# A change to a kernel

A Trainium2 kernel in raw Bass. Each change is traced through the code before it is run; then its result is given, and at the end why.

## The inputs

From the reference program:

~~~python
D_MODEL = 1024
BATCH = 1
SEQ = 512
DEPTH = 1
CHUNK = 64
SGU_BLOCK = 128
D_A = 1024
A_GROUPS = 8
A_GROUP_DIM = D_A // A_GROUPS
D_B = 1024
POOL_WINDOWS = (2, 4, 8, 16)
B_GROUPS = len(POOL_WINDOWS)
B_GROUP_DIM = D_B // B_GROUPS
D_C = 1024
CONV_WIDTH = 3
N_BRANCH = 3
SPLIT_SIZES = (D_A, D_A, D_A, D_B, D_B, D_C, D_C, D_C, D_C, N_BRANCH * D_MODEL)
N_IN = sum(SPLIT_SIZES)
SPLIT_OFFSETS = tuple(int(o) for o in np.cumsum(SPLIT_SIZES)[:-1])
RMS_EPS = 1e-6
LN_EPS = 1e-5
DEPTH_2 = 2
N_EVEN = (DEPTH_2 + 1) // 2
N_ODD = DEPTH_2 // 2
EPS = 1e-6
W_A = 1024
S5_GROUP = 16
S5_GROUPS = W_A // S5_GROUP
S5_STATE = 64
S5_DT_MIN = 1e-3
S5_DT_MAX = 1e-1
W_B = 1024
CONV_K = 31
EV_INNER = W_A + W_B
EV_IN = 2 * W_A + 3 * W_B
GLA_HEADS = 4
GLA_DV = 2048
GLA_DK = GLA_DV // 2
GLA_HK = GLA_DK // GLA_HEADS
GLA_HV = GLA_DV // GLA_HEADS
GLA_LOWRANK = 16
GLA_TAU = 16.0
GLA_CHUNK = 64
OD_IN = 2 * GLA_DK + 2 * GLA_DV + GLA_LOWRANK
_drawn_inputs = setup_inputs
def setup_inputs(seed=0):
    out = dict(first_inputs(seed))
    for name, value in second_inputs(seed + 1).items():
        if name != "x":
            out[name + "_2"] = value
    return out
def setup_inputs(seed=0):
    import zlib
    import numpy as np
    out = dict(_drawn_inputs(seed))
    spreads = {}
    factors = {'sgu_ln_g': 4.017,
     'sgu_ln_b': 8.0,
     'sgu_b': 3.22,
     'pool_b': 8.0,
     'conv_b': 8.0,
     's5_lambda_re_2': 200.0,
     's5_b_glu_2': 8.0,
     'conv_ln_b_2': 3.204,
     's5_lambda_im_2': 28.376,
     's5_log_dt_2': 30.528,
     's5_b_re_2': 38.88,
     's5_b_im_2': 39.656,
     's5_c_re_2': 39.024,
     's5_c_im_2': 38.84}
    for name, (base, spread) in spreads.items():
        noise = np.random.default_rng([zlib.crc32(name.encode()), seed]).standard_normal(out[name].shape)
        drawn = base * np.exp(spread * noise) if base else spread * noise
        out[name] = __import__('jax').numpy.asarray(drawn.astype(out[name].dtype))
    for name, factor in factors.items():
        out[name] = (out[name] * factor).astype(out[name].dtype)
    return out
~~~

## The kernel

This version passes the check below. Parts that the changes do not touch are left out, as marked.

~~~python
from contextlib import ExitStack
import numpy as np
import concourse.bass as bass
from concourse import mybir
F32 = mybir.dt.float32
F32R = mybir.dt.float32r
U32 = mybir.dt.uint32
ALU = mybir.AluOpType
ACT = mybir.ActivationFunctionType
P = 128
SEQ = 512
D = 1024
KT = D // P
TT = SEQ // P
NC = 512
RING = 4
SGU_GROUPS = 8
CHUNK = 64
# ... lines 19 to 33 left out
HV = 512
# ... lines 35 to 50 left out
JOBS = []
def _add(name, chunks=0, side=0, a=0, d=0, lo=None):
# ... lines 53 to 118 left out
def act_after(name, k=0):
    i = NAMES.index(name)
    return _sum(3, i) + (k if k else JOBS[i][3])
def dve_after(name, k=0):
    i = NAMES.index(name)
# ... lines 124 to 128 left out
    return sum(2 if m in PAIRED else 1 for m in range(n % RING, n + 1, RING) if m >= since)
SUM_FROM, SUM_TO = chunks_before("a_in.0"), chunks_before("ev_b.0")
def summed(n):
    return isinstance(n, int) and SUM_FROM <= n < SUM_TO
# ... lines 133 to 140 stand in the diff
    return h * HEAD_CHUNKS + (N_STATIC + 4)
def loaded(h, at, last=False):
    before = 16 * transfers(N_STATIC - RING) + 32
    return h * 80 + before + {V_AT: 16, R_AT: 32, QK_AT: 48 if last else 64, QK_AT + 4: 80}[at]
W_IN = {n: i * D for i, n in enumerate(
    ["a_u", "a_v", "a_z", "b_p", "b_z", "c_h", "c_b", "c_c", "c_z", "g0", "g1", "g2"])}
EV_IN = {n: i * D for i, n in enumerate(["a_in", "a_z2", "b_val", "b_gate", "b_z2"])}
class Order:
    def __init__(self, eng, sem):
        self.eng, self.sem, self.n, self.base = eng, sem, 0, 0
    def inc(self, instruction):
        instruction.then_inc(self.sem, 1)
        self.n += 1
        return self.n
    def wait(self, n=None):
        self.eng.wait_ge(self.sem, self.base + (self.n if n is None else n))
def three_branch_s5_gla_kernel(nc, a, out):
    ctx = ExitStack()
    with ctx:
        def sem(name):
            return ctx.enter_context(nc.semaphore(name))
# ... lines 162 to 173 left out
        def put(name, where, shape, dt=F32, skip=0):
            return nc.alloc_sbuf_tensor_at(name, [P, *shape], dt, offset=at[where] + skip, align_bytes=4)
# ... lines 176 to 178 left out
        HH = put("HH", "HH", [KT, SEQ], F32R)
        HL = put("HL", "HL", [KT, SEQ], F32R)
        YH = put("YH", "YH", [KT, SEQ], F32R)
        YL = put("YL", "YL", [KT, SEQ], F32R)
        ident = put("ident", "ident", [P])
# ... lines 184 to 198 left out
        PW = put("PW", "R6", [4, 2, 256])
        PWH = put("PWH", "R3", [4, 2, 256], F32R, skip=8192)
# ... lines 201 to 224 left out
        STAT = put("STAT", "SMALL", [4, 4], skip=272)
        BNA = put("BNA", "SMALL", [4, 2], skip=336)
        EPS = put("EPS", "SMALL", [2], skip=368)
# ... lines 228 to 240 left out
        XST = put("XST", "SMALL", [10, TT])
# ... lines 242 to 249 left out
        LAM64 = put("LAM64", "R6", [3, PAIRS], skip=4096)
        Q0 = put("Q0", "R6", [2, PAIRS, SEG_CH // 2], skip=4608)
        SEGV = put("SEGV", "R5", [2, 2, PAIRS, SEG])
        FIX = put("FIX", "R6", [2, FB, SEG - 1, SEG_CH - 1], skip=4608)
        PROW0 = put("PROW0", "YL", [D])
        GROW = put("GROW", "YL", [D], skip=4096)
        S = put("S", "YH", [2, PAIRS, NCH])
        YT = put("YT", "R3", [T4, D])
        YO = put("YO", "R2", [TT, D])
        YO2 = put("YO2", "R2", [TT, D])
        QK = put("QK", "R1", [4, SEQ])
        BC = put("BC", "R1", [2, SEQ], skip=8192)
        ET = put("ET", "R1", [2, SEQ], skip=12288)
        LWR = put("LWR", "R4", [KT, LOWRANK], skip=8192)
# ... lines 264 to 271 stand in the diff
        V2 = put("V2", "R5", [TT, HV], F32R)
        RR = put("RR", "R5", [4, SEQ], skip=8192)
        ATS = put("ATS", "R6", [TT, P])
        CMASK = put("CMASK", "R6", [P], skip=2048)
        SMASK = put("SMASK", "R6", [2 * SEQ], skip=2560)
        GU = put("GU", "R6", [P], skip=6656)
        LR = put("LR", "TMP", [SEQ])
        DEC = put("DEC", "TMP", [2, GCH], skip=2048)
        DD = put("DD", "TMP", [2, TT], skip=2112)
        OH = put("OH", "YH", [4, SEQ], F32R)
        OL = put("OL", "YH", [4, SEQ], F32R, skip=8192)
# ... lines 283 to 296 stand in the diff
        d_wt = nc.dram_tensor("d_wt", [P, 2, PAIRS, P], F32, kind="Internal").ap()
        d_g = nc.dram_tensor("d_g", [P, 2, PAIRS, P], F32, kind="Internal").ap()
        d_tm = nc.dram_tensor("d_tm", [P, PAIRS, P], F32, kind="Internal").ap()
        d_x1 = nc.dram_tensor("d_x1", [SEQ, D], F32, kind="Internal").ap()
# ... lines 301 to 332 left out
            "z_cent", "z_sq", "z_norm", "z_act", "ones_in"))
        sq3, std3, x2_done, sq4, std4, xn2 = (sem(n) for n in ("sq3", "std3", "x2_done", "sq4", "std4", "xn2"))
        lw_in, lw_zero, lw_hi, lw_lo, gla_consts = (sem(n) for n in (
            "lw_in", "lw_zero", "lw_hi", "lw_lo", "gla_consts"))
# ... lines 337 to 348 stand in the diff
        ng_in = sem("ng_in")
        x_turned, lr_copied, grow_in = sem("x_turned"), sem("lr_copied"), sem("grow_in")
        v_lo, ats_hi, ats_lo, xs_hi, xs_lo = (sem(n) for n in ("v_lo", "ats_hi", "ats_lo", "xs_hi", "xs_lo"))
# ... lines 352 to 354 left out
        halves_done, y2_half, yg_done = sem("halves_done"), sem("y2_half"), sem("yg_done")
        def col(name, kt, n=1):
# ... lines 357 to 366 left out
        def correction(b, ri, q, slot):
            seg = S[:, :, FB * b:FB * b + FB, :].rearrange("p r g (s j) -> p r g s j", j=SEG_CH)
            shape = [P, FB, SEG - 1, SEG_CH - 1]
            return (FIX[:, slot], seg[:, ri, :, 1:SEG, 0:SEG_CH - 1],
                    TAB[:, q, FB * b:FB * b + FB, 0:SEG_CH - 1].unsqueeze(2).to_broadcast(shape),
                    seg[:, ri ^ q, :, 0:SEG - 1, SEG_CH - 1:SEG_CH].to_broadcast(shape),
                    ALU.subtract if (ri, q) == (0, 1) else ALU.add)
        x_d = tokens(a["x"][0])
        ctx.enter_context(nc.allow_non_contiguous_dma(reason="small S5 tables, loaded once"))
        block = ctx.enter_context(nc.Block())
        A, B = [PS[:, m, :] for m in range(4)], [PS[:, 4 + m, :] for m in range(4)]
        def turned_x2(t, first=4):
            b = first + 2 * (t % 2)
            return PS[:, b:b + 2, :].rearrange("p b (k n) -> p (b k) n", n=P)
        def tile_of(x, t):
            return x[:, :, t * P:(t + 1) * P]
# ... lines 383 to 390 stand in the diff
                for g in range(2):
                    half = slice(64 * g, 64 * g + 64)
                    sp.dma_start(dst[half, :, half], src(half)).then_inc(which, 16)
# ... lines 394 to 408 left out
            def unit(name, src, col0, cols=NC):
                for q in range(4):
                    chunk(chunks_before(name) + q, src[q * 2 * P:(q + 1) * 2 * P, col0:col0 + cols])
            def vg_unit(i):
                unit(f"b_vg.{i}", ev_in, EV_IN["b_val"] + 256 * i, D + 256)
            def section(name, src, col0, rows=D):
                n0 = chunks_before(name + ".0")
# ... lines 416 to 421 left out
                with sp.Fori(0, 2) as u:
                    for q in range(per):
                        slot = q % RING
                        sp.wait_ge(w_lo, u * per + (n0 + q - RING + 1))
# ... lines 426 to 602 left out
        def _(pool):
# ... lines 604 to 639 left out
            LRE, LIM, DTL, DT, RE, IM, K, RED, HALF, EX, SN, SH, LR_, LI_, NR, T1, T2, DEN, REC, F0 = range(20)
# ... lines 641 to 758 left out
            def add_weights(job):
                name, u = job.split(".")
                for q in range(4):
# ... lines 762 to 770 left out
                    pool.dma_start(WL[:, n % RING, :, :],
                                   summands[name][q * 2 * P:(q + 1) * 2 * P, int(u) * NC:int(u) * NC + NC]
# ... lines 773 to 778 left out
            pool.wait_ge(tmp_free, 32)
            seq.inc(pool.memset(CMASK[:, :], 1.0))
            seq.inc(pool.memset(ATS[:, :, :], 0.0))
# ... lines 782 to 787 stand in the diff
            seq.inc(pool.memset(SMASK[:, :].rearrange("p (c t) -> p c t", t=CHUNK)[:, :, 0:1], 0.0))
            seq.wait()
            pool.memset(CMASK[0:CHUNK, CHUNK:P], 0.0).then_inc(gla_consts, 1)
            pool.memset(MJ8[:, 0, 2:3], 0.0).then_inc(y2_add, 8)
            pool.wait_ge(xn2, 4)
            pool.memset(YO2[:, :, :], 0.0).then_inc(y2_zero, 1)
        @block.scalar
        def _(act):
            seq = Order(act, act_seq)
            state = {"chunk": 0, "hi": 0}
# ... lines 798 to 801 left out
            def split(count=4):
                for n in range(state["chunk"], min(state["chunk"] + count, N_STATIC)):
# ... lines 804 to 806 left out
                    act.activation(WH[:, n % RING, :, :], WR[:, n % RING, :, :], ACT.Copy).then_inc(w_hi, 1)
                    if summed(n):
                        act.activation(WL[:, n % RING, :, :], WR[:, n % RING, :, :], ACT.Copy, scale=-1.0).then_inc(w_neg, 1)
                state["chunk"] = min(state["chunk"] + count, N_STATIC)
            def rms_tile(x, t, junk, sq, std):
                act.activation(junk, x, ACT.Square, accum_out=STAT[:, 0, t:t + 1]).then_inc(sq, 1)
                act.wait_ge(sq, t + 1)
                act.activation(STAT[:, 1, t:t + 1], STAT[:, 0, t:t + 1], ACT.Sqrt, scale=1.0 / D, bias=EPS[:, 0:1]).then_inc(std, 1)
            def load_sqrt(i=0):
                act.activation(BNA[:, i, 0:1], EPS[:, 0:1], ACT.Sqrt)
            def turned(job, kt0, vec):
                for m in range(4):
                    act.wait_ge(side_done, side_after(job, m + 1))
                    act.activation(HH[:, kt0 + m, :], bank(job, m), ACT.Copy, scale=col(vec, kt0 + m)).then_inc(h_hi, 1)
            def hsplit(n, j0, count, value):
                for j in range(j0, j0 + count):
                    act.wait_ge(w_loaded[j % RING], value)
                    act.wait_ge(weights_used, n + (j - RING + 1))
                    act.activation(WH[:, j % RING, :, :], WR[:, j % RING, :, :], ACT.Copy).then_inc(w_hi, 1)
# ... lines 826 to 1004 left out
            def square(x, junk, row, t, sums):
                act.activation(junk, x, ACT.Square, accum_out=XST[:, row, t:t + 1]).then_inc(sums, 1)
# ... lines 1007 to 1014 left out
            for t in range(TT):
# ... lines 1016 to 1021 left out
                act.activation(XST[:, 6, t:t + 1], XST[:, 4, t:t + 1], ACT.Identity, scale=RMS_EPS / D,
                               bias=XST[:, 3, t:t + 1]).then_inc(x_left, 1)
# ... lines 1024 to 1027 left out
                act.activation(XST[:, 7, t:t + 1], XST[:, 5, t:t + 1], ACT.Sqrt, scale=1.0 / D,
                               bias=XST[:, 6, t:t + 1]).then_inc(std2, 1)
                act.activation(XST[:, 8, t:t + 1], XST[:, 4, t:t + 1], ACT.Sqrt, scale=1.0 / D,
                               bias=XST[:, 2, t:t + 1]).then_inc(std1, 1)
# ... lines 1032 to 1110 left out
            def z_silu(kts):
                for kt in kts:
                    act.wait_ge(z_norm, kt + 1)
                    act.activation(CP[:, kt, CPAD:], CP[:, kt, CPAD:], ACT.Silu, scale=col("ln_g2", kt),
                                   bias=col("ln_b2", kt)).then_inc(z_act, 1)
# ... lines 1116 to 1170 left out
            def qk_out(n, banks):
                act.wait_ge(weights_used, n)
                for m in range(4):
                    act.activation(QK[:, m, :], banks[m], ACT.Copy).then_inc(qk_copied, 1)
            junk = [ET[:, 0, :], ET[:, 1, :], KX[:, 0, :], KX[:, 1, :]]
            def head(h, last, first=False):
                n = head_base(h)
                seq.base, seq.n = h * HSEQ_ACT, 0
                if first:
# ... lines 1180 to 1183 left out
                    act.wait_ge(lr_out, 1)
                    for r0 in (0, LR_HALF):
                        act.activation(LR[r0:r0 + LR_ONES, :], B[0][r0:r0 + LR_ONES, :], ACT.Copy).then_inc(lr_copied, 1)
                else:
                    hsplit(n, V_AT, 4, loaded(h, V_AT))
                act.wait_ge(g_out, h + 1)
# ... lines 1190 to 1194 left out
                for m in range(2):
                    seq.wait(m + 3)
                    act.activation(ET[:, m, :], ET[:, m, :], ACT.Ln, bias=1.0).then_inc(e_abs, 1)
                act.wait_ge(g_scan, h * 2 + 1)
                act.activation(ET[:, :, :], BC[:, :, :], ACT.Exp, scale=1.0 / GLA_TAU).then_inc(e_q, 1)
                act.activation(DEC[:, :, :], BC[:, :, :].rearrange("p k (c t) -> p k c t", t=CHUNK)[:, :, :, CHUNK - 1],
                               ACT.Exp, scale=1.0 / GLA_TAU).then_inc(dec_in, 1)
# ... lines 1202 to 1207 left out
                act.activation(ET[:, :, :], BC[:, :, :], ACT.Exp, scale=-1.0 / GLA_TAU).then_inc(e_ke, 1)
                if not first:
                    hsplit(n, R_AT + 1, 2, loaded(h, R_AT))
                act.wait_ge(g_scan, h * 2 + 2)
                act.wait_ge(ke_done, h + 1)
                act.activation(ET[:, :, :], KX[:, :, :], ACT.Exp, scale=1.0 / GLA_TAU).then_inc(e_d, 1)
                hsplit(n, R_AT + 3, 1, loaded(h, R_AT))
                if not first:
                    act.wait_ge(weights_used, n + 4)
                    for m in range(4):
                        act.activation(V2[:, m, :], A[m], ACT.Copy).then_inc(v_copied, 1)
                seq.inc(act.activation(STAT[:, 2, 0:1], EPS[:, 0:1], ACT.Silu))
                hsplit(n, QK_AT, 3, loaded(h, QK_AT, last))
                act.wait_ge(weights_used, n + 8)
                for m in range(4):
                    act.activation(RR[:, m, :], B[m], ACT.Silu).then_inc(r_copied, 1)
# ... lines 1224 to 1265 stand in the diff
            head(0, False, True)
            with act.Fori(1, HEADS - 1) as h:
                head(h, False)
            head(HEADS - 1, True)
            for t in range(TT):
                for u in range(2):
                    act.wait_ge(y2_half, 2 * t + u + 1)
                    act.activation(JUNK2[:, u, :], YO2[:, t, u * NC:(u + 1) * NC], ACT.Square,
                                   accum_out=STAT[:, 2 * u, t:t + 1]).then_inc(sq5, 1)
                    if u == 0:
                        act.wait_ge(sq5, 3 * t + 1)
                        act.activation(STAT[:, 1, t:t + 1], STAT[:, 0, t:t + 1], ACT.Copy, scale=1.0 / D, bias=RMS_EPS).then_inc(sq5, 1)
                act.wait_ge(sq5, 3 * t + 3)
                act.activation(STAT[:, 0, t:t + 1], STAT[:, 2, t:t + 1], ACT.Sqrt, scale=1.0 / D,
                               bias=STAT[:, 1, t:t + 1]).then_inc(std5, 1)
        @block.vector
        def _(dve):
            seq = Order(dve, dve_seq)
            state = {"chunk": 0, "via": 0}
            def split(count=4):
                for n in range(state["chunk"], min(state["chunk"] + count, N_STATIC)):
# ... lines 1287 to 1290 left out
                    dve.tensor_tensor(WL[:, s, :, :], WR[:, s, :, :], WH[:, s, :, :].bitcast(F32),
                                      ALU.subtract).then_inc(w_lo, SUM_TO - SUM_FROM + 1 if n == SUM_TO else 1)
# ... lines 1293 to 1296 left out
            def tile_done(job, t, n0):
                if t < TT - 1:
                    dve.wait_ge(tiles_done, n0 + t + 1)
# ... lines 1300 to 1304 left out
            def turned(job, kt0, vec, version):
                for m in range(4):
                    kt = kt0 + m
                    dve.wait_ge(h_hi, 8 * version + kt + 1)
                    dve.scalar_tensor_tensor(HL[:, kt, :], bank(job, m), col(vec, kt), HH[:, kt, :].bitcast(F32),
                                             ALU.mult, ALU.subtract).then_inc(h_lo, 1)
            def hsplit(n, j0, count):
                for j in range(j0, j0 + count):
                    s = j % RING
                    dve.wait_ge(w_hi, n + (j + 1))
                    dve.tensor_tensor(WL[:, s, :, :], WR[:, s, :, :], WH[:, s, :, :].bitcast(F32),
                                      ALU.subtract).then_inc(w_lo, 1)
# ... lines 1317 to 1473 left out
            for i in range(2):
                dve.wait_ge(pw_hi, i + 1)
                w, hi = PW[:, 2 * i:2 * i + 2, :, :], PWH[:, 2 * i:2 * i + 2, :, :]
# ... lines 1477 to 1609 left out
            def recurrence():
# ... lines 1611 to 1616 left out
                for j in range(SEG_CH - 1):
# ... lines 1618 to 1630 left out
                    last = seq.inc(dve.tensor_tensor(nxt[:, 0:1], nxt[:, 0:1], w2[:, 1:2], ALU.add))
# ... lines 1632 to 1634 left out
                for g in range(1, SEG):
# ... lines 1636 to 1647 left out
                    last = seq.inc(dve.tensor_tensor(nxt[:, 0:1], nxt[:, 0:1], s2[:, 1:2], ALU.add))
# ... lines 1649 to 1774 left out
            def out_add(t):
                tile_done("ev_b.1", t, TT - 1)
                dve.tensor_tensor(YO[:, t, NC:D], bank("ev_b.1", t), YO[:, t, NC:D], ALU.add).then_inc(banks_dve, 1)
# ... lines 1778 to 1784 left out
            def x2_norm(t):
                dve.wait_ge(std4, t + 1)
                rstd_tile(t)
                dve.scalar_tensor_tensor(XN2[:, t, :], X1[:, t, :], STAT[:, 3, t:t + 1], GROW[:, :], ALU.mult, ALU.mult).then_inc(xn2, 1)
            def x2_lo(t):
                dve.wait_ge(h_hi, 40 + t + 1)
                dve.tensor_tensor(tile_of(HL, t), turned_x2(t), tile_of(HH, t).bitcast(F32), ALU.subtract).then_inc(h_lo, 1)
            def values_lo(t):
                dve.wait_ge(v_copied, t + 1)
                dve.tensor_tensor(V2L[:, t, :], A[t], V2[:, t, :].bitcast(F32), ALU.subtract).then_inc(v_lo, 1)
# ... lines 1795 to 1820 left out
            dve.tensor_tensor(lw_part(LR_LOW), LWR[:, :, :].unsqueeze(2).to_broadcast([P, KT, 2, LOWRANK]),
                              lw_part(0).bitcast(F32), ALU.subtract).then_inc(lw_lo, 1)
            values_lo(2)
            dve.wait_ge(gla_consts, 1)
            hsplit(head_base(0), V_AT, 2)
# ... lines 1826 to 1831 stand in the diff
                if first:
                    values_lo(TT - 1)
                hsplit(n, V_AT + 2, 2)
                for m in range(2):
                    dve.wait_ge(e_abs, h * 2 + (m + 1))
                    dve.scalar_tensor_tensor(ET[:, m, :], B[m], 0.0, ET[:, m, :], ALU.min, ALU.subtract).then_inc(g_read, 1)
                dve.wait_ge(g_read, h * 2 + 2)
                dve.tensor_tensor_scan(BC[:, :, :].rearrange("p k t -> p (k t)"), SMASK[:, :],
                                       ET[:, :, :].rearrange("p k t -> p (k t)"), 0.0, ALU.mult, ALU.add).then_inc(g_scan, 1)
                if first:
                    hsplit(n, R_AT, 3)
                dve.wait_ge(e_q, h + 1)
                dve.wait_ge(qk_copied, h * 4 + 4)
                dve.scalar_tensor_tensor(QD[:, :, :], QK[:, 0:2, :], float(HK) ** -0.5, ET[:, :, :], ALU.mult, ALU.mult).then_inc(qd_done, 1)
# ... lines 1846 to 1848 left out
                dve.tensor_tensor(KE[:, :, :], QK[:, 2:4, :], ET[:, :, :], ALU.mult).then_inc(ke_done, 1)
                dve.wait_ge(g_scan, h * 2 + 1)
                b4 = BC[:, :, :].rearrange("p k (c t) -> p (k c) t", t=CHUNK)
                dve.tensor_tensor(KX[:, :, :].rearrange("p k (c t) -> p (k c) t", t=CHUNK),
                                  b4[:, :, CHUNK - 1:CHUNK].to_broadcast([P, 2 * GCH, CHUNK]), b4, ALU.subtract).then_inc(g_scan, 1)
# ... lines 1854 to 1874 left out
                dve.tensor_tensor(KX0[:, :, :], KX[:, :, 0:P], DD[:, :, 1:2].to_broadcast([P, 2, P]), ALU.mult).then_inc(kx_done, 1)
                dve.tensor_tensor(QX3[:, :, :], QX[:, :, 3 * P:], DD[:, :, 2:3].to_broadcast([P, 2, P]), ALU.mult).then_inc(qx_done, 1)
                hsplit(n, R_AT + (3 if first else 1), 1 if first else 3)
                for m in range(0 if first else 4):
                    dve.wait_ge(v_copied, h * 4 + (m + 1))
                    dve.tensor_tensor(V2L[:, m, :], A[m], V2[:, m, :].bitcast(F32), ALU.subtract).then_inc(v_lo, 1)
                hsplit(n, QK_AT, 3)
                def scale_rr(m):
                    dve.wait_ge(r_copied, h * 4 + (m + 1))
                    dve.tensor_scalar(RR[:, m, :], RR[:, m, :], col("gla_norm_g", m), None, ALU.mult).then_inc(rr_in, 1)
                dve.wait_ge(sc_out, h + 1)
                dve.memset(BNA[:, 0, 1:2], 0.0)
                for t in range(TT):
                    dve.copy_predicated(ATS[:, t, :], CMASK[:, :].bitcast(U32), A[2][:, t * P:(t + 1) * P]).then_inc(ats_copied, 1)
                dve.wait_ge(ats_copied, h * 5 + 4)
# ... lines 1890 to 1958 stand in the diff
                head(h, False)
            head(HEADS - 1, True)
# ... lines 1961 to 1968 stand in the diff
                                  ALU.mult).then_inc(yg_done, 1)
            def last_norm(t):
                dve.wait_ge(std5, t + 1)
                seq.inc(dve.reciprocal(STAT[:, 3, t:t + 1], STAT[:, 0, t:t + 1]))
                seq.wait()
                dve.wait_ge(yg_done, 2 * t + 2)
                for cols in ([slice(0, D)] if t < TT - 1 else [slice(0, NC), slice(NC, D)]):
                    dve.scalar_tensor_tensor(YO2[:, t, cols], YG2[:, t, cols], STAT[:, 3, t:t + 1], X1[:, t, cols],
# ... lines 1977 to 1986 left out
        def _(pe):
# ... lines 1988 to 1999 left out
            def free_bank(name, m):
# ... lines 2001 to 2003 left out
                a, d, lo = JOBS[i - 2][3:]
                if lo:
                    pe.wait_ge(h_lo, lo[1] - 3 + m)
# ... lines 2007 to 2012 left out
            halves = ((0, 0), (0, 1), (1, 0))
            nowait = lambda kt: None
# ... lines 2015 to 2019 left out
            def unit(n0, out_banks, acts, kt_ready, rows, tok=None, slot0=0, per=4, chunks=None, bank_ready=None,
                     by_tile=False, before_tile=None, kks=(0, 1)):
                if by_tile:
                    for m in range(4):
                        if before_tile:
                            before_tile(m)
                        for q in range(4):
                            if m == 0:
                                low_ready(n0 + q)
                            for kk in range(2):
                                kt = 2 * q + kk
                                if m == 0:
                                    kt_ready(kt)
                                for i, (wi, ai) in enumerate(halves):
                                    mm = pe.matmul(out_banks[m], tok(acts(kt)[ai], m), (WH, WL)[wi][:, q, kk, :],
                                                   start=(kt == 0 and i == 0), stop=(kt == KT - 1 and i == 2))
                            if m == 3:
                                mm.then_inc(weights_used, 1)
                            elif q == 3:
                                mm.then_inc(tiles_done, 1)
                    return
                for q in chunks or range(per):
                    s = (slot0 + q) % RING
                    low_ready(n0 + q)
                    for kk in kks:
                        kt = 2 * q + kk
                        kt_ready(kt)
                        for m in range(4):
                            if bank_ready and kt == 0:
                                bank_ready(m)
                            for i, (wi, ai) in enumerate(halves):
                                w, x = (WH, WL)[wi], acts(kt)[ai]
                                if rows:
                                    st, mv = tok(x, m), w[:, s, kk, :]
                                else:
                                    st, mv = w[:, s, kk, m * P:(m + 1) * P], x
                                mm = pe.matmul(out_banks[m], st, mv, start=(kt == 0 and i == 0), stop=(kt == 2 * per - 1 and i == 2))
                    if kks[-1] == 1:
                        mm.then_inc(weights_used, 1)
# ... lines 2059 to 2066 left out
            H, Y = acts_of(HH, HL), acts_of(YH, YL)
            def section(name, acts, r, rows=False, tok=tile, per=4, units=(0, 1), by_tile=False):
                for u in units:
# ... lines 2070 to 2072 left out
                    unit(chunks_before(job), [bank(job, m) for m in range(4)], acts, r if u == 0 else (lambda kt: None),
                         rows, tok, per=per, by_tile=by_tile and u == 1,
                         bank_ready=None if by_tile else (lambda m: free_bank(job, m)))
# ... lines 2076 to 2083 left out
            def turn_tokens(job, x, s, tok=tile):
                def part(i, t):
# ... lines 2086 to 2266 left out
            def ev_a(u, chunks, kks=(0, 1)):
                unit(chunks_before(f"ev_a.{u}"), [bank(f"ev_a.{u}", m) for m in range(4)], H,
                     ready(h_lo, 3) if u == 0 else (lambda kt: None), True, tile, chunks=chunks,
                     bank_ready=lambda m: free_bank("ev_a.0", m) if u == 0 else pe.wait_ge(banks_act, act_after("glu.1", m + 1)),
# ... lines 2271 to 2304 left out
            unit(chunks_before("ev_b.1"), [bank("ev_b.1", m) for m in range(4)], H, nowait, True, tile, by_tile=True,
                 before_tile=lambda m: turn_x2(0) if m == TT - 1 else None)
            turn_x2(1)
            unit(N_STATIC, A, H, nowait, True, tile, by_tile=True, before_tile=first_values)
            pe.wait_ge(lw_lo, 1)
            for kt in range(KT):
# ... lines 2311 to 2324 stand in the diff
                    unit(n + V_AT, A, H, nowait, False, chunks=(0,), bank_ready=lambda m: pe.wait_ge(v_lo, m + 1))
                    pe.wait_ge(lr_copied, 2)
                else:
                    unit(n + V_AT, A, H, nowait, True, tile, chunks=(0,), bank_ready=lambda m: pe.wait_ge(y2_add, h * 8 + (m + 1)))
                    pe.wait_ge(y2_add, h * 8 + 6)
                    pe.wait_ge(qk_copied, h * 4 + 2)
                pe.wait_ge(gu_in, h * 96 + 96)
                for m in range(2):
                    rows = slice(m * LR_HALF, (m + 1) * LR_HALF)
                    mm = pe.matmul(B[m], GU[rows, :], LR[rows, :], start=True, stop=True)
                mm.then_inc(g_out, 1)
                if first:
                    unit(n + V_AT, A, H, nowait, False, chunks=(1, 2, 3))
                else:
                    unit(n + V_AT, A, H, nowait, True, tile, chunks=(1, 2, 3))
                    pe.wait_ge(qk_copied, h * 4 + 4)
                    pe.wait_ge(y2_add, h * 8 + 8)
                pe.wait_ge(g_read, h * 2 + 2)
                unit(n + R_AT, B, H, nowait, False)
# ... lines 2344 to 2348 left out
                for t in range(TT):
                    for k in range(2):
                        pe.matmul(A[2][:, t * P:(t + 1) * P], KE[:, k, t * P:(t + 1) * P], QD[:, k, t * P:(t + 1) * P],
                                  start=(k == 0), stop=(k == 1))
                for t in range(TT):
                    for k in range(2):
# ... lines 2355 to 2425 stand in the diff
                head(h, False)
            head(HEADS - 1, True)
def kernel(**inputs):
# ... lines 2429 to 2438 left out
    out = nc.dram_tensor("out_0_dram", (1, SEQ, D), _mybir.dt.float32, kind="ExternalOutput").ap()
# ... lines 2440 to 2442 left out
~~~

## The check

Each version is built for the chip and then run in the instruction-level simulator with its race detector on. The run must end, and the outputs must be finite and agree with the reference within bounds. A version can fail by a data race, a semaphore race, a deadlock, NaN or inf, wrong values, a read of memory that it has not written, or a refusal by the build. The simulator fills memory that was never written with NaN and refuses most reads of bytes that still belong to an earlier tile.

## Change 1, to the kernel above

~~~diff
--- before.py
+++ after.py
@@ -133,8 +133,9 @@
 S5_OUT = 14
 HEAD_CHUNKS = 16
 V_AT, R_AT, QK_AT = 0, 4, 8
-HSEQ_ACT, HSEQ_DVE = 6, 12
-TILE_PAIRS = [(0, 1), (0, 2), (1, 2), (0, 3), (1, 3), (2, 3)]
+HSEQ_ACT, HSEQ_DVE = 6, 14
+TILE_PAIRS = [(0, 1), (0, 2), (0, 3), (1, 2), (1, 3), (2, 3)]
+BLOCKS = 4 * (TT - 1) + 1
 def out_at(last):
     return QK_AT if last else QK_AT + 4
 def head_base(h):
@@ -264,8 +265,9 @@
         LWHL = put("LWHL", "R4", [KT, P], F32R)
         QD = put("QD", "R4", [2, SEQ])
         KE = put("KE", "R4", [2, SEQ], skip=4096)
-        KD1 = put("KD1", "R4", [2, TT, CHUNK], skip=8192)
-        XSH = put("XSH", "R4", [6, P], F32R, skip=12288)
+        KD1 = put("KD1", "YL", [2, TT, CHUNK], skip=2048)
+        SH = put("SH", "R4", [BLOCKS, P], F32R, skip=8192)
+        SL = put("SL", "YL", [BLOCKS, P], F32R, skip=4096)
         PROW1 = put("PROW1", "R4", [D])
         YG2 = put("YG2", "R5", [TT, D])
         JUNK2 = put("JUNK2", "YL", [2, NC])
@@ -283,14 +285,11 @@
         OH3 = put("OH3", "HH", [4, SEQ], F32R)
         OL3 = put("OL3", "HL", [4, SEQ], F32R)
         V2L = put("V2L", "YH", [TT, HV], F32R)
-        XSL = put("XSL", "YH", [6, P], F32R, skip=8192)
-        ATSH = put("ATSH", "YH", [TT, P], F32R, skip=12288)
-        ATSL = put("ATSL", "YH", [TT, P], F32R, skip=14336)
         QX = put("QX", "R1", [2, SEQ], skip=8192)
         KX0 = put("KX0", "YL", [2, P])
         QX3 = put("QX3", "YL", [2, P], skip=1024)
-        ON = put("ON", "YL", [TT, HV], skip=8192)
-        KX = put("KX", "YL", [2, SEQ], skip=8192)
+        KX = put("KX", "YL", [2, SEQ], skip=12288)
+        ONEC = put("ONEC", "R6", [8], skip=7168)
         PS = ctx.enter_context(nc.psum_tensor("PS", [P, 8, NC], F32))
         def bank(name, m):
             return PS[:, 4 * (NAMES.index(name) % 2) + m, :]
@@ -337,12 +336,12 @@
         gu_in = sem("gu_in")
         e_abs, g_scan, e_q, e_ke, e_d, dec_in, qd_done, kx_done, qx_done = (sem(n) for n in (
             "e_abs", "g_scan", "e_q", "e_ke", "e_d", "dec_in", "qd_done", "kx_done", "qx_done"))
-        lr_out, g_out, sc_out, xs_out, o_out, ot_out = (sem(n) for n in (
-            "lr_out", "g_out", "sc_out", "xs_out", "o_out", "ot_out"))
+        lr_out, g_out, sc_out, xs_out, o_out, sm_out = (sem(n) for n in (
+            "lr_out", "g_out", "sc_out", "xs_out", "o_out", "sm_out"))
         qk_copied, v_copied, r_copied = (sem(n) for n in (
             "qk_copied", "v_copied", "r_copied"))
-        g_read, ats_copied, on_done, y2_add = (sem(n) for n in (
-            "g_read", "ats_copied", "on_done", "y2_add"))
+        g_read, ats_copied, sq_sum, y2_add = (sem(n) for n in (
+            "g_read", "ats_copied", "sq_sum", "y2_add"))
         o_sq, o_std, o_f, o_hi, o_lo, rr_in = (sem(n) for n in (
             "o_sq", "o_std", "o_f", "o_hi", "o_lo", "rr_in"))
         y2_zero = sem("y2_zero")
@@ -383,8 +382,9 @@
         def lw_part(c0):
             return LWHL[:, :, :].rearrange("p k (m c) -> p k m c", m=2)[:, :, :, c0:c0 + LOWRANK]
         def pair_scores(i):
-            return A[1][:, i * P:(i + 1) * P] if i < 4 else B[3][:, (i - 4) * P:(i - 3) * P]
-        pair_groups = ((A[1][:, :], slice(0, 4)), (B[3][:, 0:2 * P], slice(4, 6)))
+            return B[2 + i // 3][:, (i % 3) * P:(i % 3 + 1) * P]
+        pair_groups = ((0, B[2][:, 0:3 * P], slice(1, 4)), (1, B[3][:, 0:2 * P], slice(5, 7)), (1, B[3][:, 2 * P:3 * P], slice(9, 10)))
+        diagonal = slice(0, BLOCKS, 4)
         @block.sync
         def _(sp):
             def halves_out(dst, src, which):
@@ -782,6 +782,7 @@
             seq.inc(pool.memset(SMASK[:, :], 1.0))
             seq.inc(pool.memset(LR[:, :], 1.0))
             seq.inc(pool.memset(GU[:, :], 0.0))
+            seq.inc(pool.memset(ONEC[:, :], 1.0))
             seq.wait()
             seq.inc(pool.affine_select(out=CMASK[:, :], in_=CMASK[:, :], compare_op=ALU.is_ge, fill=0.0, base=0,
                                        pattern=[[1, P]], channel_multiplier=-1))
@@ -1224,42 +1225,33 @@
                 seq.wait(5)
                 seq.inc(act.activation(STAT[:, 2, 0:1], EPS[:, 0:1], ACT.Sqrt))
                 act.wait_ge(ats_copied, h * 5 + 5)
-                act.activation(ATSH[:, :, :], ATS[:, :, :], ACT.Copy).then_inc(ats_hi, 1)
-                for i, (scores, pairs) in enumerate(pair_groups):
-                    act.wait_ge(xs_out, h * 2 + (i + 1))
-                    act.activation(XSH[:, pairs, :].rearrange("p s i -> p (s i)"), scores, ACT.Copy).then_inc(xs_hi, 1)
+                act.activation(SH[:, diagonal, :], ATS[:, :, :], ACT.Copy).then_inc(ats_hi, 1)
+                for group, scores, blocks in pair_groups:
+                    act.wait_ge(xs_out, h * 2 + (group + 1))
+                    act.activation(SH[:, blocks, :].rearrange("p s i -> p (s i)"), scores, ACT.Copy).then_inc(xs_hi, 1)
+                hsplit(n, QK_AT + 3, 1, loaded(h, QK_AT, last))
                 def square(m):
                     act.wait_ge(o_out, h * 4 + (m + 1))
-                    act.activation(KE[:, m - 2, :] if last and m > 1 else junk[m], A[m], ACT.Square, accum_out=STAT[:, 0, m:m + 1]).then_inc(o_sq, 1)
-                def out_hi(which):
-                    act.wait_ge(o_f, h * 4 + (which + 1))
-                    part = tile_of(OH3, which), tile_of(RR, which)
-                    if not last:
-                        part = OH[:, which, :], RR[:, which, :]
-                    act.activation(part[0], part[1], ACT.Copy).then_inc(o_hi, 1)
+                    act.activation(junk[m], A[m], ACT.Square).then_inc(o_sq, 1)
+                def out_hi(m):
+                    act.wait_ge(o_f, h * 4 + (m + 1))
+                    act.activation((OH3 if last else OH)[:, m, :], RR[:, m, :], ACT.Copy).then_inc(o_hi, 1)
+                def out_std(sums):
+                    act.wait_ge(sm_out, h + 1)
+                    act.activation(STAT[:, 1, :], sums[:, 0:8 * TT].rearrange("p (t c) -> p t c", c=8)[:, :, 0], ACT.Sqrt,
+                                   scale=1.0 / HV, bias=EPS[:, 0:1]).then_inc(o_std, 1)
                 if last:
-                    hsplit(n, QK_AT + 3, 1, loaded(h, QK_AT, last))
-                    def norm(t):
-                        square(t)
-                        act.wait_ge(o_sq, h * 4 + (t + 1))
-                        act.activation(STAT[:, 1, t:t + 1], STAT[:, 0, t:t + 1], ACT.Sqrt, scale=1.0 / HV,
-                                       bias=EPS[:, 0:1]).then_inc(o_std, 1)
-                    norm(0)
-                    norm(1)
-                    out_hi(0)
-                    norm(2)
-                    norm(3)
-                    for t in range(1, TT):
-                        out_hi(t)
+                    for m in range(4):
+                        square(m)
+                        out_hi(m)
+                    out_std(A[3])
                     return
-                hsplit(n, QK_AT + 3, 1, loaded(h, QK_AT, last))
                 for m in range(4):
                     square(m)
-                act.wait_ge(o_sq, h * 4 + 4)
-                act.activation(STAT[:, 1, :], STAT[:, 0, :], ACT.Sqrt, scale=1.0 / HV, bias=EPS[:, 0:1]).then_inc(o_std, 1)
+                for m in range(4):
+                    out_hi(m)
                 hsplit(n, out_at(last), 2, loaded(h, out_at(last)))
-                for m in range(4):
-                    out_hi(m)
+                out_std(A[0])
                 if not last:
                     qk_out(n + 12, B)
                     hsplit(n, out_at(last) + 2, 2, loaded(h, out_at(last)))
@@ -1826,6 +1818,7 @@
             seq0 = seq.n
             def chunks4(v):
                 return v.rearrange("p k (t c i) -> p k t c i", c=2, i=CHUNK)
+            junk = [ET[:, 0, :], ET[:, 1, :], KX[:, 0, :], KX[:, 1, :]]
             def head(h, last, first=False):
                 n = head_base(h)
                 seq.base, seq.n = h * HSEQ_DVE + seq0, 0
@@ -1890,69 +1883,65 @@
                 dve.tensor_copy(ATS[0:CHUNK, :, CHUNK:P],
                                 A[3][0:CHUNK, 0:TT * CHUNK].rearrange("p (t i) -> p t i", i=CHUNK)).then_inc(ats_copied, 1)
                 dve.wait_ge(ats_hi, h + 1)
-                dve.tensor_tensor(ATSL[:, :, :], ATS[:, :, :], ATSH[:, :, :].bitcast(F32), ALU.subtract).then_inc(ats_lo, 1)
-                for i, (scores, pairs) in enumerate(pair_groups):
-                    dve.wait_ge(xs_hi, h * 2 + (i + 1))
-                    dve.tensor_tensor(XSL[:, pairs, :].rearrange("p s i -> p (s i)"), scores,
-                                      XSH[:, pairs, :].rearrange("p s i -> p (s i)").bitcast(F32), ALU.subtract).then_inc(xs_lo, 1)
+                dve.tensor_tensor(SL[:, diagonal, :], ATS[:, :, :], SH[:, diagonal, :].bitcast(F32), ALU.subtract).then_inc(ats_lo, 1)
+                for i, (group, scores, blocks) in enumerate(pair_groups):
+                    dve.wait_ge(xs_hi, h * 3 + (i + 1))
+                    dve.tensor_tensor(SL[:, blocks, :].rearrange("p s i -> p (s i)"), scores,
+                                      SH[:, blocks, :].rearrange("p s i -> p (s i)").bitcast(F32), ALU.subtract).then_inc(xs_lo, 1)
                 for m in range(4):
                     scale_rr(m)
+                hsplit(n, QK_AT + 3, 1)
+                def gated(m):
+                    dve.wait_ge(o_out, h * 4 + (m + 1))
+                    dve.tensor_tensor(RR[:, m, :], A[m], RR[:, m, :], ALU.mult).then_inc(o_f, 1)
+                def out_lo(m):
+                    dve.wait_ge(o_hi, h * 4 + (m + 1))
+                    hi, lo = (OH3, OL3) if last else (OH, OL)
+                    dve.tensor_tensor(lo[:, m, :], RR[:, m, :], hi[:, m, :].bitcast(F32), ALU.subtract).then_inc(o_lo, 1)
+                def add_squares(m):
+                    dve.wait_ge(o_sq, h * 4 + (m + 2))
+                    return seq.inc(dve.tensor_tensor(junk[m], junk[m], junk[m + 1], ALU.add))
+                def sum_squares():
+                    seq.wait(add_squares(2))
+                    dve.tensor_tensor(junk[0], junk[0], junk[2], ALU.add).then_inc(sq_sum, 1)
+                def out_rstd():
+                    dve.wait_ge(o_std, h + 1)
+                    seq.inc(dve.reciprocal(STAT[:, 3, :], STAT[:, 1, :]))
+                    seq.wait()
+                dve.wait_ge(rr_in, h * 4 + 4)
+                gated(0)
                 if last:
-                    def norm(t):
-                        dve.wait_ge(o_std, h + t + 1)
-                        seq.inc(dve.reciprocal(STAT[:, 3, t:t + 1], STAT[:, 1, t:t + 1]))
-                        seq.wait()
-                        dve.tensor_scalar(ON[:, t, :], A[t], STAT[:, 3, t:t + 1], None, ALU.mult).then_inc(on_done, 1)
-                    def gated(t):
-                        dve.wait_ge(ot_out, h * 4 + (t + 1))
-                        dve.tensor_tensor(tile_of(RR, t), A[t].rearrange("p (m i) -> p m i", i=P), tile_of(RR, t), ALU.mult).then_inc(o_f, 1)
-                    def out_lo(t):
-                        dve.wait_ge(o_hi, h * 4 + (t + 1))
-                        dve.tensor_tensor(tile_of(OL3, t), tile_of(RR, t), tile_of(OH3, t).bitcast(F32), ALU.subtract).then_inc(o_lo, 1)
-                    norm(0)
-                    dve.wait_ge(rr_in, h * 4 + 4)
-                    gated(0)
-                    norm(1)
                     out_lo(0)
-                    hsplit(n, QK_AT + 3, 1)
-                    gated(1)
-                    norm(2)
-                    norm(3)
+                gated(1)
+                add_squares(0)
+                if last:
                     out_lo(1)
-                    gated(2)
-                    gated(3)
+                gated(2)
+                if last:
                     out_lo(2)
+                gated(3)
+                if last:
                     out_lo(3)
+                sum_squares()
+                if last:
+                    out_rstd()
                     dve.wait_ge(y2_zero, 1)
                     dve.wait_ge(y2_add, h * 8 + 8)
                     return
-                hsplit(n, QK_AT + 3, 1)
-                dve.wait_ge(o_std, h + 1)
-                seq.inc(dve.reciprocal(STAT[:, 3, :], STAT[:, 1, :]))
-                seq.wait()
-                for m in range(TT):
-                    dve.tensor_scalar(ON[:, m, :], A[m], STAT[:, 3, m:m + 1], None, ALU.mult).then_inc(on_done, 1)
-                if not last:
-                    hsplit(n, out_at(last), 2)
-                dve.wait_ge(rr_in, h * 4 + 4)
-                for m in range(5):
-                    if m < 4:
-                        dve.wait_ge(ot_out, h * 4 + (m + 1))
-                        dve.tensor_tensor(RR[:, m, :], A[m], RR[:, m, :], ALU.mult).then_inc(o_f, 1)
-                    if m:
-                        dve.wait_ge(o_hi, h * 4 + m)
-                        dve.tensor_tensor(OL[:, m - 1, :], RR[:, m - 1, :], OH[:, m - 1, :].bitcast(F32), ALU.subtract).then_inc(o_lo, 1)
-                if not last:
-                    hsplit(n, out_at(last) + 2, 2)
+                for m in range(4):
+                    out_lo(m)
+                hsplit(n, out_at(last), 2)
+                out_rstd()
+                hsplit(n, out_at(last) + 2, 2)
                 dve.wait_ge(y2_zero, 1)
                 dve.wait_ge(y2_add, h * 8 + 8)
-                for u in range(0 if last else 2):
+                for u in range(2):
                     if u:
                         hsplit(n, HEAD_CHUNKS + V_AT, 2)
                     dve.wait_ge(weights_used, n + (out_at(last) + 2 * (u + 1)))
                     for t in range(TT):
-                        dve.tensor_tensor(YO2[:, t, u * NC:(u + 1) * NC], (A, B)[u][t], YO2[:, t, u * NC:(u + 1) * NC],
-                                          ALU.add).then_inc(y2_add, 1)
+                        dve.scalar_tensor_tensor(YO2[:, t, u * NC:(u + 1) * NC], (A, B)[u][t], STAT[:, 3, t:t + 1],
+                                                 YO2[:, t, u * NC:(u + 1) * NC], ALU.mult, ALU.add).then_inc(y2_add, 1)
                 assert seq.n == HSEQ_DVE
             head(0, False, True)
             with dve.Fori(1, HEADS - 1) as h:
@@ -1961,8 +1950,8 @@
             seq.base, seq.n = 0, seq.base + seq.n
             def last_add(t, u):
                 dve.wait_ge(halves_done, 2 * t + u + 1)
-                dve.tensor_tensor(YO2[:, t, u * NC:(u + 1) * NC], (B, A)[u][t], YO2[:, t, u * NC:(u + 1) * NC],
-                                  ALU.add).then_inc(y2_half, 1)
+                dve.scalar_tensor_tensor(YO2[:, t, u * NC:(u + 1) * NC], (B, A)[u][t], STAT[:, 3, t:t + 1],
+                                         YO2[:, t, u * NC:(u + 1) * NC], ALU.mult, ALU.add).then_inc(y2_half, 1)
             def weigh(t, u):
                 dve.wait_ge(y2_half, 2 * t + u + 1)
                 dve.tensor_tensor(YG2[:, t, u * NC:(u + 1) * NC], YO2[:, t, u * NC:(u + 1) * NC], PROW1[:, u * NC:(u + 1) * NC],
@@ -2311,14 +2300,15 @@
                 for i, x in enumerate(H(kt)):
                     mm = pe.matmul(B[0], LWHL[:, kt, :], x, start=(kt == 0 and i == 0), stop=(kt == KT - 1 and i == 1))
             mm.then_inc(lr_out, 1)
-            def out_tile(n0, acts, t, u):
-                for kt in range(4):
+            def out_tile(n0, acts, t, u, kts=range(4)):
+                for kt in kts:
                     if t == 0 and kt % 2 == 0:
                         pe.wait_ge(w_lo, n0 + (2 * u + kt // 2 + 1))
                     for i, (wi, ai) in enumerate(halves):
                         mm = pe.matmul((B, A)[u][t], tile(acts(kt)[ai], t), (WH, WL)[wi][:, 2 * u + kt // 2, kt % 2, :],
                                        start=(kt == 0 and i == 0), stop=(kt == 3 and i == 2))
-                mm.then_inc(halves_done, 1)
+                if kts[-1] == 3:
+                    mm.then_inc(halves_done, 1)
             def head(h, last, first=False):
                 n = head_base(h)
                 if first:
@@ -2355,71 +2345,63 @@
                         mm = pe.matmul(A[3][0:CHUNK, t * CHUNK:(t + 1) * CHUNK], KD1[:, k, t, :],
                                        QD[:, k, t * P + CHUNK:(t + 1) * P], start=(k == 0), stop=(k == 1))
                 mm.then_inc(sc_out, 1)
-                def product(out, weights, moving, start, stop):
-                    for i, (wi, ai) in enumerate(halves):
-                        mm = pe.matmul(out, weights[wi], moving[ai], start=start and i == 0, stop=stop and i == 2,
-                                       skip_group_check=True)
-                    return mm
-                def attend(t):
-                    mm = product(A[t], (ATSH[:, t, :], ATSL[:, t, :]), (V2[:, t, :], V2L[:, t, :]), True, t == 0)
-                    for s in range(t):
-                        i = TILE_PAIRS.index((s, t))
-                        if i == 4:
-                            pe.wait_ge(xs_lo, h * 2 + 2)
-                        mm = product(A[t], (XSH[:, i, :], XSL[:, i, :]), (V2[:, s, :], V2L[:, s, :]), False, s == t - 1)
+                def attend(m):
+                    for s in range(TT):
+                        for i, (wi, ai) in enumerate(halves):
+                            scores = (SH, SL)[ai][:, 4 * s:3 * s + TT, :].rearrange("p b i -> p (b i)")
+                            mm = pe.matmul(A[m][:, s * P:SEQ], (V2, V2L)[wi][:, s, m * P:(m + 1) * P], scores,
+                                           start=(s == 0 and i == 0), stop=(s == TT - 1 and i == 2), skip_group_check=True)
                     mm.then_inc(o_out, 1)
+                def square_sums(out):
+                    pe.wait_ge(sq_sum, h + 1)
+                    for t in range(TT):
+                        mm = pe.matmul(out[:, 8 * t:8 * t + 8], ET[:, 0, t * P:(t + 1) * P], ONEC[:, :], start=True, stop=True)
+                    mm.then_inc(sm_out, 1)
                 for i, (s, t) in enumerate(TILE_PAIRS):
-                    if i == 4:
-                        pe.wait_ge(r_copied, h * 4 + 4)
+                    if i % 3 == 0:
+                        pe.wait_ge(r_copied, h * 4 + (3 + i // 3))
                     for k in range(2):
                         key = KX0[:, k, :] if s == 0 and t > 1 else KX[:, k, s * P:(s + 1) * P]
                         query = QX3[:, k, :] if t == 3 and s < 2 else QX[:, k, t * P:(t + 1) * P]
                         mm = pe.matmul(pair_scores(i), key, query, start=(k == 0), stop=(k == 1))
-                    if i in (3, 5):
+                    if i % 3 == 2:
                         mm.then_inc(xs_out, 1)
                 if last:
                     O = acts_of(OH3, OL3)
-                    def turn_out(t):
-                        pe.wait_ge(on_done, h * 4 + (t + 1))
-                        for m in range(4):
-                            mm = pe.transpose(A[t][:, m * P:(m + 1) * P], ON[:, t, m * P:(m + 1) * P], ident[:, :])
-                        mm.then_inc(ot_out, 1)
                     pe.wait_ge(ats_lo, h + 1)
-                    attend(0)
-                    pe.wait_ge(xs_lo, h * 2 + 1)
-                    attend(1)
-                    attend(2)
-                    turn_out(0)
-                    attend(3)
-                    turn_out(1)
-                    for t in range(TT):
-                        pe.wait_ge(o_lo, h * 4 + (t + 1))
+                    pe.wait_ge(xs_lo, h * 3 + 3)
+                    for m in range(4):
+                        attend(m)
+                    first_kts, last_kt = range(3), [3]
+                    for kts in (first_kts, last_kt):
                         for u in range(2):
+                            pe.wait_ge(o_lo, h * 4 + (kts[-1] + 1))
+                            if u:
+                                pe.wait_ge(o_sq, h * 4 + 1)
+                            out_tile(n + out_at(last), O, 0, u, kts)
+                    pe.wait_ge(o_f, h * 4 + 4)
+                    square_sums(A[3])
+                    for t in range(1, TT):
+                        for u in range(2):
+                            if u:
+                                pe.wait_ge(o_std, h + 1) if t == TT - 1 else pe.wait_ge(o_sq, h * 4 + (t + 1))
                             out_tile(n + out_at(last), O, t, u)
-                            if t == u == 0:
-                                turn_out(2)
-                                turn_out(3)
                     return
-                else:
-                    unit(n + QK_AT, B, H, nowait, False, chunks=(0,),
-                         bank_ready=lambda m: pe.wait_ge(xs_lo, h * 2 + 2) if m == 3 else None)
-                    pe.wait_ge(ats_lo, h + 1)
-                    pe.wait_ge(xs_lo, h * 2 + 1)
-                    for t in range(TT):
-                        attend(t)
-                    unit(n + QK_AT, B, H, nowait, False, chunks=(1,))
-                pe.wait_ge(on_done, h * 4 + 4)
-                for m in range(4):
-                    for t in range(TT):
-                        mm = pe.transpose(A[m][:, t * P:(t + 1) * P], ON[:, t, m * P:(m + 1) * P], ident[:, :])
-                    mm.then_inc(ot_out, 1)
-                if not last:
-                    unit(n + QK_AT, B, H, nowait, False, chunks=(2, 3))
+                unit(n + QK_AT, B, H, nowait, False, chunks=(0,),
+                     bank_ready=lambda m: pe.wait_ge(xs_lo, h * 3 + (1 if m == 2 else 3)) if m >= 2 else None)
+                pe.wait_ge(ats_lo, h + 1)
+                pe.wait_ge(xs_lo, h * 3 + 3)
+                for m in range(4):
+                    attend(m)
+                unit(n + QK_AT, B, H, nowait, False, chunks=(1, 2))
+                pe.wait_ge(o_f, h * 4 + 1)
+                square_sums(A[0])
+                unit(n + QK_AT, B, H, nowait, False, chunks=(3,))
                 O = acts_of(OH, OL)
                 o_ready = lambda kt: pe.wait_ge(o_lo, h * 4 + (kt + 1))
                 free_b = lambda m: pe.wait_ge(qk_copied, h * 4 + (4 + m + 1))
                 unit(n + out_at(last), A, O, o_ready, True, tile, slot0=0, per=2,
-                     bank_ready=lambda m: pe.wait_ge(o_f, h * 4 + (m + 1)))
+                     bank_ready=lambda m: pe.wait_ge(o_f, h * 4 + (m + 1)) if m else pe.wait_ge(o_std, h + 1))
                 unit(n + (out_at(last) + 2), B, O, nowait, True, tile, slot0=2, per=2, bank_ready=free_b)
             head(0, False, True)
             with pe.Fori(1, HEADS - 1) as h:
~~~

### Trace

1. The hunks in order.
- Constants: `HSEQ_DVE` 12 to 14, `TILE_PAIRS` reordered, `BLOCKS` = 13.
- Buffers: `KD1` moves to YL+2048; `SH` at R4+8192 and `SL` at YL+4096 replace XSH, XSL, ATSH and ATSL; `ON` goes; `KX` moves to YL+12288; `ONEC` is added at R6+7168.
- Semaphores: `ot_out` and `on_done` become `sm_out` and `sq_sum`.
- Helpers: pair scores move from A[1]/B[3] to B[2]/B[3], in three copy groups, plus a `diagonal` slice.
- Pool: memset of ONEC.
- Scalar: score splits, squares without accumulator, `out_hi`, one `out_std` per head.
- Vector: gating straight from PSUM, sums of squares, rstd applied in the output adds.
- Tail: `last_add` scales by STAT row 3.
- Tensor: `out_tile` takes kts; `attend` makes a transposed output; `square_sums` replaces the transposes.

2. Block indices. `attend` takes `SH[:, 4*s:3*s+TT]`: s=0 gives 0..3, s=1 gives 4..6, s=2 gives 8..9, s=3 gives 12. Are all written? The diagonal writes 0, 4, 8, 12; the groups write 1:4, 5:7 and 9:10. Pairs 0..2 are (0,1),(0,2),(0,3) in B[2], pairs 3,4 are (1,2),(1,3), and pair 5 is (2,3), in B[3]. Blocks 7, 10 and 11 are unwritten and unread. Widths 512, 384, 256 and 128 match `A[m][:, s*P:SEQ]`.

3. Arithmetic of `attend`. The stationary `V2[:, s, m*P:(m+1)*P]` has keys on partitions, and the moving scores have keys on partitions and queries along columns. The output is head columns by tokens. The only `start` is s=0, i=0, which covers all 512 columns, so later partial columns accumulate. The result is the transposed layout that RR and `out_tile` need, so dropping the transposes is sound. Since rstd is per token, it commutes with the output matmul, and each head's output add multiplies by `STAT[:, 3, t:t+1]`.

4. Bytes. SH is 13*512 = 6656, R4 8192..14848, below the 15360 that XSH reached. In YL: KX0 0..1024, QX3 1024..2048, KD1 2048..4096, SL 4096..10752, KX 12288..16384. They are disjoint and fit the 16384 of `YL`. GROW at 4096..8192 is read by `x2_norm` on the Vector queue before head 0. PROW0 already overlapped KX0 and QX3; its reader and other early YL users are in left-out lines. ONEC ends at 7200, inside the 8192 bytes PW takes in R6.

5. ONEC before its reader. Pool's `seq.inc(pool.memset(ONEC...` is followed by `seq.wait()`, then `gla_consts`. Vector waits for `gla_consts` before head 0, and PE reads ONEC only after `sq_sum` from Vector. That chain closes it.

6. Score banks. Pair 0 writes B[2] after `r_copied` h*4+3, and pair 3 writes B[3] after h*4+4. `xs_out` rises at i=2 and i=5, two per head, matching `h*2 + (group+1)`. `xs_hi` and `xs_lo` rise three per head, matching h*3. The QK unit writes B[2] after `xs_lo` h*3+1 and B[3] after h*3+3. Attends wait for `ats_lo` and `xs_lo` h*3+3, which follow all reads of A[2] and A[3].

7. V2L shares YH 0..8192 with OH. Can `out_hi` overwrite V2L during an attend? In ordinary heads all four `square(m)` precede `out_hi`, so `o_out` has reached h*4+4. In the last head the target is OH3 in HH, whose V and R reads precede the attends on PE, and the Trainium skill's TensorE page has matmuls complete in program order. Closed.

8. Squares. `square(0..3)` write ET and KX rows. KX is no longer read once `o_out` rises, because the pair matmuls come earlier on PE. `add_squares(0)` waits for o_sq +2 and `add_squares(2)` for +4; `seq.wait` then covers both additions before the final add into ET[:,0]. That final add signals `sq_sum`. PE forms four 8-column products at columns 0, 8, 16, 24, and `out_std` reads column 0 of each: exactly the 512-entry sum per token. The next head's ET write follows `out_std`, which waited for `sm_out`. The two new increments account for 12 becoming 14.

9. Deadlock in an ordinary head. Scalar squares, waits for o_f, writes OH. Vector gates 0..3, sums, waits for o_hi, then splits chunks 12 and 13. Scalar's split of 13 needs `weights_used` n+10, which PE gives in chunks (1,2), before `square_sums`. `out_std` needs `sm_out`, available with `sq_sum` and o_f +1. PE chunk 3 then allows `qk_out` and the splits of 14 and 15. No cycle.

10. Last head. Scalar alternates `square(m)` and `out_hi(m)`; Vector does gated(0), out_lo(0), gated(1), then needs o_sq +2, which follows out_hi(0). That advances. PE runs kts 0..2 after o_lo +3, with A[0] also after o_sq +1, then kt 3 after o_lo +4. `halves_done` rises only for `kts[-1] == 3`, giving 1 and 2 for t=0. A[3] receives sums after o_f +4 and `sq_sum`, and is overwritten at t=3 only after `o_std`. A[1] and A[2] wait for their squares.

11. Bank reuse in ordinary heads. A[0] takes the sums after o_f +1 and `sq_sum`; the output unit takes it after `o_std`. For A[1..3], o_f covers the Vector read, and o_lo +1 implies out_hi(0), which follows all squares on Scalar. Closed.

12. STAT. `last_norm(t)` overwrites STAT[:,3,t] after `std5`, which follows both `y2_half` of tile t, so both `last_add` reads are over. In a new head, `out_rstd` comes after `sc_out`, and PE reached that past `y2_add` h*8+8. Closed.

13. Are there simultaneous accesses to one PSUM bank? `square(m)` on Scalar and `gated(m)` on Vector both wait only for o_out h*4+m+1 and both read A[m]. Likewise, after `xs_hi` h*3+2, Vector reads `B[3][:, 0:2*P]` while Scalar may still read `B[3][:, 2*P:3*P]`. The Trainium skill's PSUM page says two engines on one bank and quadrant collide on silicon, reads against reads included. Nothing printed orders these pairs. Neither pair includes a write, so no byte is raced; whether the simulator flags two reads is not settled by the lines. This suspicion stays open.

14. Operands. The ones matmul is fp32 on both sides from SBUF; the output adds take one PSUM input, an SBUF scalar and an SBUF tensor. SH and SL are written as F32R by Scalar and Vector. All are legal.

15. Weighing. Counts, layouts, lifetimes and waits close. The one fault candidate is the read-read sharing of A[m] and B[3], a hazard on the chip that a detector of conflicting writes would not report. The riskiest new write is the sum into A[3] of the last head, closed by `pe.wait_ge(o_f, h * 4 + 4)` and `sq_sum`. The forecast is a pass, with a bank conflict as the main alternative.

Verdict before the run: it passes the check (chance of passing: 69 in 100).

### Result

The version failed with a data race.

~~~text
PsumBankConflict: PSUM bank conflict (core 0): DVE READ(PS) and the earlier Activation READ(PS) both use PSUM bank 7, partitions 0-31, and nothing orders them: the earlier instruction is Activation instruction #675 and engine DVE is only synchronized with Activation instructions through #674.
Prior Instruction I-3158 : ACT Activation wait:S[xs_out]>=2 out=[dt.float32r@SH_144_set+1152:[[1664, 128], [1, 128]]] in=[dt.float32@PS_set+3840:[[4096, 128], [1, 128]], 0, 1, 0] func=ActivationFunctionType.Copy  update:S[xs_hi]++1
Current Instruction I-5549 : DVE TensorTensor wait:S[xs_hi]>=2 out=[dt.float32r@SL_145_set+640:[[1664, 128], [1, 256]]] in=[dt.float32@PS_set+3584:[[4096, 128], [1, 256]], dt.float32@SH_144_set+640:[[1664, 128], [1, 256]]] op=AluOpType.subtract  update:S[xs_lo]++1
~~~

## Trying a fix

Step 13 found this fault. Bank 7 is `B[3]`: Vector's I-5549 subtracts its first 256 columns after `xs_hi` 2, while Scalar's I-3158, the third score copy, may still read columns 256 to 383. That step's unordered `square(m)` and `gated(m)` need the same cure.

~~~diff
--- before.py
+++ after.py
@@ -1886,5 +1886,5 @@
                 dve.tensor_tensor(SL[:, diagonal, :], ATS[:, :, :], SH[:, diagonal, :].bitcast(F32), ALU.subtract).then_inc(ats_lo, 1)
                 for i, (group, scores, blocks) in enumerate(pair_groups):
-                    dve.wait_ge(xs_hi, h * 3 + (i + 1))
+                    dve.wait_ge(xs_hi, h * 3 + (3 if group else 1))
                     dve.tensor_tensor(SL[:, blocks, :].rearrange("p s i -> p (s i)"), scores,
                                       SH[:, blocks, :].rearrange("p s i -> p (s i)").bitcast(F32), ALU.subtract).then_inc(xs_lo, 1)
@@ -1894,4 +1894,5 @@
                 def gated(m):
                     dve.wait_ge(o_out, h * 4 + (m + 1))
+                    dve.wait_ge(o_sq, h * 4 + (m + 1))
                     dve.tensor_tensor(RR[:, m, :], A[m], RR[:, m, :], ALU.mult).then_inc(o_f, 1)
                 def out_lo(m):
~~~

Both `B[3]` subtractions now follow all three Scalar copies, and each `gated(m)` follows `square(m)`. Scalar's copies wait for no `xs_lo`. In the last head `square(m + 1)` waits through `out_hi(m)` only for `gated(m)`, which needs square m, so no cycle forms. No count or byte changes. The remaining risk is a second fault in the left-out lines, such as a reader of the moved YL or R4 buffers. Chance of passing: 80 in 100.

The patched version passed the check.

The pass confirms both waits together. The patch cures both shared reads, `B[3]` by the `xs_hi` wait and `A[m]` by the added `o_sq` wait, but no run tested the second alone, and the patched version was not run on a chip. Scalar's third copy could instead have waited for Vector's second `xs_lo` increment of the head.

## Why change 1 failed

The rule is on the Trainium skill's PSUM page: two engines on one bank and quadrant collide even when both only read, and at disjoint columns. Colliding reads mostly return wrong data, so a chip would be harmed where they overlap. Before the change each score bank had one copy and Vector waited for it, and Vector read the attention output in `A` only after `o_std`, which followed the squares.

The trace in hindsight. Step 13 named both pairs and the rule, then left them open. It assumed that a pair without a write might pass the race detector, and step 15 hardened that into a hazard that "a detector of conflicting writes would not report". Nothing supported this: the rule that step 13 cites includes reads against reads.

Step 6 had counted three `xs_hi` for two banks without asking what the second one covers: `h * 3 + (i + 1)` gives 2 while the third copy is still to come. Step 13's other suspicion, both engines reading `A[m]` after `o_out`, was equally sound by the code. The patched version has neither pair.

To carry over. When a change lets two engines access one PSUM bank in the same 32-partition quadrant, check that something orders every such pair of accesses, in either direction, reads and disjoint columns included. A wait for just the piece that an engine consumes, or a signal that releases both engines, does not order them.
